# A change to a kernel

A Trainium2 kernel in raw Bass. Each change is traced through the code before it is run; then its result is given, and at the end why.

## The inputs

From the reference program:

~~~python
D_MODEL = 1024
BATCH = 1
SEQ = 512
DEPTH = 1
D_CONV = D_MODEL
CONV_WIDTH = 3
HEAD_DIM = 64
N_HEADS = D_MODEL // HEAD_DIM
N_KV_HEADS = N_HEADS // 8
GROUP = N_HEADS // N_KV_HEADS
WINDOW = 128
BLOCK = 128
N_BUCKETS = 32
MAX_DISTANCE = 128
D_FF = 4 * D_MODEL
EPS = 1e-6
NEG_INF = -1e30
Q_COLS = N_HEADS * HEAD_DIM
KV_COLS = N_KV_HEADS * HEAD_DIM
IN_COLS = 3 * D_CONV + Q_COLS + 2 * KV_COLS + 2 * D_MODEL
SPLITS = (D_CONV, 2 * D_CONV, 3 * D_CONV,
          3 * D_CONV + Q_COLS,
          3 * D_CONV + Q_COLS + KV_COLS,
          3 * D_CONV + Q_COLS + 2 * KV_COLS,
          3 * D_CONV + Q_COLS + 2 * KV_COLS + D_MODEL)
kernel_name = "hybrid_conv_swa_gated_block"
_drawn_inputs = setup_inputs
def setup_inputs(seed: int = 0) -> dict:
    key = jax.random.key(seed)
    ks = jax.random.split(key, 14)
    f32 = jnp.float32
    nrm = lambda k, shape, scale: jax.random.normal(k, shape, f32) * scale
    return {
        "x": nrm(ks[0], (BATCH, SEQ, D_MODEL), 1.0),
        "attn_norm_g": 1.0 + nrm(ks[1], (DEPTH, D_MODEL), 0.05),
        "w_in": nrm(ks[2], (DEPTH, D_MODEL, IN_COLS), D_MODEL ** -0.5),
        "conv_w": nrm(ks[3], (DEPTH, CONV_WIDTH, D_CONV), CONV_WIDTH ** -0.5),
        "w_conv_out": nrm(ks[4], (DEPTH, D_CONV, D_MODEL), D_CONV ** -0.5),
        "attn_sinks": nrm(ks[5], (DEPTH, N_HEADS), 0.5),
        "rel_bias": nrm(ks[6], (N_BUCKETS, N_HEADS), 0.5),
        "w_attn_out": nrm(ks[7], (DEPTH, Q_COLS, D_MODEL), Q_COLS ** -0.5),
        "w_o": nrm(ks[8], (DEPTH, D_MODEL, D_MODEL), D_MODEL ** -0.5),
        "mlp_norm_g": 1.0 + nrm(ks[9], (DEPTH, D_MODEL), 0.05),
        "w_up": nrm(ks[10], (DEPTH, D_MODEL, D_FF), D_MODEL ** -0.5),
        "w_down": nrm(ks[11], (DEPTH, D_FF, D_MODEL), D_FF ** -0.5),
        "final_norm_g": 1.0 + nrm(ks[12], (D_MODEL,), 0.05),
    }
def setup_inputs(seed=0):
    import zlib
    import numpy as np
    out = dict(_drawn_inputs(seed))
    spreads = {}
    factors = {'attn_sinks': 8.0}
    for name, (base, spread) in spreads.items():
        noise = np.random.default_rng([zlib.crc32(name.encode()), seed]).standard_normal(out[name].shape)
        drawn = base * np.exp(spread * noise) if base else spread * noise
        out[name] = __import__('jax').numpy.asarray(drawn.astype(out[name].dtype))
    for name, factor in factors.items():
        out[name] = (out[name] * factor).astype(out[name].dtype)
    return out
~~~

## The kernel

This version passes the check below. Parts that the changes do not touch are left out, as marked.

~~~python
from contextlib import ExitStack
import numpy as np
import concourse.bass as bass
from concourse import mybir
F32 = mybir.dt.float32
F32R = mybir.dt.float32r
ALU = mybir.AluOpType
ACT = mybir.ActivationFunctionType
P = 128
D = 1024
T = 512
KT = D // P
TB = T // P
HEADS, KV, HD = 16, 2, 64
# ... lines 15 to 18 left out
SCALE = HD ** -0.5
COL_B, COL_C, COL_X, COL_Q = 0, D, 2 * D, 3 * D
COL_KV = 4 * D
COL_GC = COL_KV + 2 * KV * HD
# ... lines 23 to 27 left out
STAGES = 13
# ... lines 29 to 76 left out
    before = [m for m in range(n) if slots[m] == slots[n]]
# ... lines 78 to 99 left out
def frees(engine, half, t):
    return sum(FREES[KINDS[x]][half] == engine for x in range(t + 1))
class Pass:
    def __init__(self, reg, first, end):
        self.reg, self.first, self.end = reg, first, end
# ... lines 105 to 117 left out
def build(nc, x, attn_norm_g, w_in, conv_w, w_conv_out, attn_sinks, rel_bias, w_attn_out, w_o,
          mlp_norm_g, w_up, w_down, final_norm_g, out):
    ctx = ExitStack()
    with ctx:
# ... lines 122 to 139 left out
        bias = place("bias", [P, HEADS, 2 * P])
        qs = place("qs", [P, KT, 2, P], F32R)
        khi = place("khi", [P, KV, T], F32R)
        vnat = place("vnat", [P, TB, KV * HD])
# ... lines 144 to 149 left out
        klo = place("klo", [P, KV, T], F32R)
        pr = place("pr", [P, 2, 4, 2 * P])
        pt = place("pt", [P, 2, 2, 4 * P], F32R)
        vs = place("vs", [P, 2, KV, 2, HD], F32R)
        pv_low = place("pv_low", [HD, T])
# ... lines 155 to 172 left out
        one, two = ([o + BUF * i for i in range(4)] for o in (one_at, two_at))
# ... lines 174 to 185 left out
        hs_at = [qa_at + 2 * BUF, qa_at + 3 * BUF, two[3], two_at + 4 * KV * T + 4 * 8 * 2 * P]
# ... lines 187 to 191 left out
        pr_at = two_at + 4 * KV * T
# ... lines 193 to 201 left out
        rbt = place("rbt", [HEADS, BUCKETS])
        rrow_at = top[0]
        prow = place("prow", [5 * KT, P])
        ext = place("ext", [HEADS, 3 * P])
        rrow = place("rrow", [P, T], offset=rrow_at)
        vdif = place("vdif", [P, TB - 1, KV * HD], offset=rrow_at)
        sink = place("sink", [P, HEADS])
# ... lines 209 to 222 left out
        bias_rows = nc.dram_tensor("bias_rows", (HEADS, 3 * P), F32)
        h_sums = nc.dram_tensor("h_sums", (4, 2, P, 8 * P), F32)
        pair = [ctx.enter_context(nc.psum_tensor(f"pair{i}", [P, 2, T], F32)) for i in range(4)]
        bank = [pair[i // 2][:, i % 2, :] for i in range(8)]
# ... lines 227 to 230 left out
        B_SC, B_PT, B_PV, B_VT = 2, 4, 6, 3
        B_KV, B_TILE = 2, 2
        Q_REGION = {N2: 0, M5: 2, M3: 2}
# ... lines 234 to 336 left out
        def rows_of(b):
            return slice(P * ((b + 2) % TB), P * ((b + 2) % TB) + P)
# ... lines 339 to 352 left out
        def block_values(n, kb):
            t = vnat[:, cols(n, 1), :] if kb else vdif[:, cols(n - 1, 1), :]
            return t.rearrange("p b (g d) -> p (b g) d", g=KV)
# ... lines 356 to 359 left out
        def _(sp):
# ... lines 361 to 403 left out
            band = bass.AP(bias_rows, 0, [[1, P], [3 * P, HEADS], [1, 2 * P]])
# ... lines 405 to 481 left out
        def _(pool):
# ... lines 483 to 491 left out
            pool.dma_start(sink[:, :], bass.AP(attn_sinks.tensor, 0, [[0, P], [1, HEADS]])).then_inc(table_in, 16)
# ... lines 493 to 502 left out
            for b in range(BUCKETS):
                dist = np.flatnonzero(bucket == b)
                m0, n = 2 * P - 1 - int(dist[-1]), len(dist)
                g.tensor_copy(ext[:, m0:m0 + n], rbt[:, b:b + 1].to_broadcast([HEADS, n])).then_inc(ext_step, 1)
# ... lines 507 to 517 left out
            pool.wait_ge(q_low, 5)
            add_q(N4, 1, 0, q_t4_in)
            store_sum(M5)
            store_sum(M7)
            store_sum(M3)
            def mask(n, qd):
                for part, done in enumerate((pt_hi, pt_ready)):
                    pool.wait_ge(done, 4 * n + qd + 1)
                    g.affine_select(out=pt[:, part, 0, :], in_=pt[:, part, 1, :], compare_op=ALU.is_ge, fill=0.0, base=-P,
                                    pattern=[[0, 4], [1, P]], channel_multiplier=1).then_inc(pt_masked, 1)
            def add_t3(s):
                pool.wait_ge(b12_in, 16 * s) if s else pool.wait_ge(t3_base, 16)
                if s == GA:
                    pool.wait_ge(hs_in[HS.index(M7)], 32)
                pool.dma_start(home_rows(home_of(s, "T3")), weights(s, 1, 1), accum_op=ALU.add).then_inc(t3_in, 16)
            pool.wait_ge(hs_out, 16 * 8)
            pool.dma_start(home_rows(home_of(GC, "T3")), weights(GC, 0, 1)).then_inc(t3_base, 16)
            def t1_first(s):
                pool.dma_start(home_rows(home_of(s, "T1")), weights(s, 0, 0)).then_inc(t1_base, 16)
            def t1_second(s):
                pool.wait_ge(t1_base, 16 * (s + 1))
                pool.dma_start(home_rows(home_of(s, "T1")), weights(s, 0, 1), accum_op=ALU.add).then_inc(t1_in, 16)
            for n in range(1, TB - 1):
                if n == 2:
                    add_t3(GC)
                for qd in range(QUADS):
                    mask(n, qd)
            mask(TB - 1, 0)
            wait_strip(pool, S_MIX + 10)
            t1_first(GC)
            t1_second(GC)
            for qd in range(1, QUADS):
                mask(TB - 1, qd)
            for s in range(GA, STAGES):
                add_t3(s)
                if s == WO:
                    pool.wait_ge(s_lo, part_no(AO, M7) + 1)
                else:
                    wait_used(pool, s - 1, M1 if s == AO else M7)
                t1_first(s)
                t1_second(s)
            def gain(b):
                pool.wait_ge(ss3_ready, b + 1)
                ch = early(b)
                r = res[:, b, 512 * ch:512 * ch + 512]
                g.tensor_tensor(r, r, gfin[:, 512 * ch:512 * ch + 512], ALU.mult).then_inc(gained, 1)
            pool.wait_ge(gfin_in, 16)
            gain(0)
            gain(1)
        N_ZEROED = 1
        @block.tensor
        def _(pe):
            mm = nc.tensor.matmul
            def transposed_strip(s, step, it, t, tstep, rhs, hooks={}):
                first = first_of(it)
                w = wgt[weight_slot(s + step * first)][:, :, :].rearrange("p c (k n) -> p c k n", k=KT)
                quarters = [(j, e) for j in range(2) for e in range(2)]
                for q, (j, e) in enumerate(quarters):
                    if e == 0 and t + tstep * first > 0:
                        who = FREES[KINDS[t - 1 + tstep * first]][j]
                        wait(pe, (free_act if who == "A" else free_dve)[j],
                             at(lambda v: frees(who, j, v), t - 1, tstep, it))
                    if j == 0:
                        wait(pe, lo_ready, at(lambda v: 2 * v + e + 1, s, step, it))
                    for k in range(4 * e, 4 * e + 4):
                        half = cols(j * P, P)
                        wh, wl = w[:, 0, k, half], w[:, 1, k, half]
                        mm(bank[j][:, :], wh, rhs[:, 0, k, :], start=(k == 0), stop=False)
                        mm(bank[j][:, :], wh, rhs[:, 1, k, :], start=False, stop=False)
                        last = mm(bank[j][:, :], wl, rhs[:, 0, k, :], start=False, stop=(k == KT - 1))
                    if e == 1:
                        last.then_inc(half_ready[j], 1)
                    for f in hooks.get(q, ()):
                        f()
            def scores(n, qd):
                if qd == 0:
                    pe.wait_ge(free_dve[1], 1)
                    wait(pe, qs_ready, 2 * n + 2)
                wait(pe, logits, 4 * n + qd)
                kbs, lo = keys_of(n)
                keys = cols((n + kbs[0] - 1) * P, len(kbs) * P)
                for i in range(4):
                    head = 4 * qd + i
# ... lines 601 to 608 stand in the diff
                wait(pe, pt_ready, 4 * n + qd)
                for i in range(4):
                    c = 2 * (i % 2) + i // 2
                    last = nc.tensor.transpose(bank[B_PT][:, c * P:(c + 1) * P], pr[:, qd % 2, i, P:2 * P], ident[:, :])
                last.then_inc(t_ready, 1)
            def values(n, qd):
                wait(pe, pt_ready, 4 * n + (qd + 1))
                if qd == 0:
                    wait(pe, vs_ready, n + 1)
                wait(pe, pv_out, 4 * n + qd)
                kg = qd // 2
                steps = [(kb, part) for kb in reversed(keys_of(n)[0]) for part in range(2)]
                for e, (kb, part) in enumerate(steps):
                    if e == 2:
                        wait(pe, pt_masked, 8 * n + (2 * qd - 6))
                    last = mm(bank[B_PV][:, :], vs[:, kb, kg, :, :].rearrange("p a d -> p (a d)"), pt[:, part, kb, :],
                              start=(e == 0), stop=(e == len(steps) - 1))
                last.then_inc(pv_ready, 1)
            def tile_place(k):
                return bank[B_TILE + k % 4][:, 2 * P * (k // 4):2 * P * (k // 4) + 2 * P]
            def x_transposes(b):
                pe.wait_ge(xn_ready, b + 1)
                for n in range(4):
                    for k in (n, n + 4):
                        last = nc.tensor.transpose(tile_place(k)[:, P * (b % 2):P * (b % 2) + P],
                                                   xn[:, b, k * P:(k + 1) * P], ident[:, :])
                    if b % 2:
                        last.then_inc(xt_ready, 1)
            def idle_transposes(n):
                for _ in range(n):
                    nc.tensor.transpose(bank[KT - 2][:, 3 * P:T], ident[:, :], ident[:, :])
            pe.wait_ge(ident_step, 3)
            idle_transposes(25)
            pe.wait_ge(rows_in, 16 * 3)
            nc.tensor.transpose(bank[KT - 1][:, T - 5 * KT:T], prow[:, :], ident[0:5 * KT, 0:5 * KT]).then_inc(par_t, 1)
            x_transposes(0)
            x_transposes(1)
            idle_transposes(4)
            def q_product(i, between={}):
                at_ = Q_ORDER.index(i)
                whi, wlo = (t[:, :].rearrange("p (k n) -> p k n", k=4) for t in (q_hi[at_ % 2], q_lo[i]))
                if i in HS:
                    ahi, alo = hs_hi[HS.index(i)][:, :, :], hs_lo[HS.index(i)][:, :, :]
                else:
                    ahi, alo = (four_of(h[:, part, :, :], *{M1: (0, 0), N2: (0, 1), N4: (1, 1)}[i]) for part in range(2))
                acc = four(Q_REGION.get(i, 3))
                for kind in range(3):
                    w, a_ = ((whi, ahi), (whi, alo), (wlo, ahi))[kind]
                    early_ = i in (M1, N2)
                    if early_ and kind < 2:
                        order = [(k, f) for k in range(4) for f in range(4)]
                    elif early_:
                        order = [(k, f) for e in range(2) for f in range(4) for k in (2 * e, 2 * e + 1)]
                    else:
                        by_k = i in (M6, M5) and kind == 0
                        order = [(k, f) for k in range(4) for f in range(4)] if by_k else \
                            [(k, f) for f in range(4) for k in range(4)]
                        if kind == 0:
                            pe.wait_ge(q_high, {M6: 7, M5: 9}.get(i, at_ + 7))
                        elif kind == 2:
                            pe.wait_ge(q_low, at_ + 3)
                        if i in HS:
                            if kind == 0:
                                pe.wait_ge(hs_split, H_HIGHS[i] + 1)
                            elif kind == 1:
                                pe.wait_ge(hs_ready, H_SUMS[i] + 1)
                    seen = 0
                    for k, f in order:
                        if i in (M6, M5) and kind == 0 and (k, f) == (2, 0):
                            pe.wait_ge(q_high, {M6: 8, M5: 10}[i])
                        if early_ and k + 1 > seen:
                            seen = k + 1
                            if kind == 0:
                                pe.wait_ge(h_hi, 4 * at_ + k + 1)
                                pe.wait_ge(q_high, k + 1 if i == M1 else 4 + k // 2 + 1)
                            elif kind == 1:
                                pe.wait_ge(h_ready, 4 * at_ + k + 1)
                            elif k % 2 == 0:
                                pe.wait_ge(q_low, 2 * at_ + k // 2 + 1)
                        last = mm(acc[:, f, :], w[:, k, f * P:(f + 1) * P], a_[:, k, :],
                                  start=(i in (M1, N2, M5) and kind == 0 and k == 0 and f % 2 == 0),
                                  stop=(kind == 2 and k == 3), skip_group_check=True)
                        if kind == 2 and k == 3 and f % 2 == 1:
                            last.then_inc(q_prod, 1)
                    if kind in between:
                        between[kind]()
            def late_transposes():
                pe.wait_ge(h_ready, 8)
                x_transposes(2)
                x_transposes(3)
            def kv_strip():
                w = wgt[weight_slot(S_KV)][:, :, :].rearrange("p c (k n) -> p c k n", k=KT)
                for j in range(2):
                    if j:
                        pe.wait_ge(wide, 4)
                    for at_, k in enumerate(KV_ORDER):
                        if j == 0:
                            pe.wait_ge(lo_ready, k // 4 + 1)
                            pe.wait_ge(h_ready, 8 + max(LATE_TILES.index(k), 1) + 1)
                        half = cols((1 - j) * P, P)
                        wh, wl = w[:, 0, k, half], w[:, 1, k, half]
                        first, end = at_ == 0, at_ == KT - 1
                        acc = bank[B_KV + j][:, :]
                        mm(acc, wh, h[:, 0, k, :], start=first, stop=False)
                        mm(acc, wh, h[:, 1, k, :], start=False, stop=False)
                        last = mm(acc, wl, h[:, 0, k, :], start=False, stop=end)
                    last.then_inc(half_ready[j], 1)
            q_product(M1)
            q_product(N2, {0: late_transposes})
            kv_strip()
            pe.wait_ge(q_c11_base, 1)
            def value_transposes():
                pe.wait_ge(free_act[0], 1)
                pe.wait_ge(free_dve[1], 1)
                for b in range(TB):
                    last = nc.tensor.transpose(bank[B_VT][:, b * P:(b + 1) * P], ty[:, 1, b * P:(b + 1) * P],
                                               ident[:, :])
                last.then_inc(vt_done, 1)
            q_product(M6)
            q_product(M5)
            pe.wait_ge(q_c12_base, 1)
            q_product(M7)
            value_transposes()
            pe.wait_ge(q_c22_base, 1)
            q_product(M3)
            pe.wait_ge(q_c22, 1)
            q_product(N4)
            pe.wait_ge(q_c11, 1)
            def mixer_block(n, it, before):
                def on(f, m, qd):
                    return lambda: f(m, qd)
                prev = before is not None
                transposed_strip(S_MIX, 3, it, S_MIX, 3, h, hooks={
                    1: [on(values, before, 2)] if prev else [],
                    2: [on(scores, n, 0)] + ([on(transpose_probs, before, 3)] if prev else [])})
                transposed_strip(S_MIX + 1, 3, it, S_MIX + 1, 3, h, hooks={
                    0: ([on(values, before, 3)] if prev else []) + [on(scores, n, 1)],
                    2: [on(transpose_probs, n, 0)],
                    3: [on(scores, n, 2)]})
                transposed_strip(S_MIX + 2, 3, it, S_MIX + 2, 3, h, hooks={
                    0: [on(values, n, 0)],
                    1: [on(transpose_probs, n, 1)],
                    2: [on(scores, n, 3)],
# ... lines 752 to 759 stand in the diff
                        last = nc.tensor.transpose(four(r)[:, k, b * P:(b + 1) * P],
                                                   res[:, 2 * i + b, 512 * j + k * P:512 * j + (k + 1) * P], ident[:, :])
                last.then_inc(rt_ready, 1)
            def mixed_transposes(at_, r):
                i, j = CORNERS[at_]
                pe.wait_ge(mix_done, at_ + 1)
                pe.wait_ge(mix_ready, at_) if at_ in (1, 2) else None
                for k in range(4):
                    for b in range(2):
                        c = P * (k % 2)
                        last = nc.tensor.transpose(four(r)[:, k, b * P:(b + 1) * P],
                                                   four_of(mixed, i, j)[:, 2 * b + k // 2, c:c + P], ident[:, :])
                last.then_inc(mix_t, 1)
            def row_transposes():
                pe.wait_ge(rbc_ready, 1)
                pe.wait_ge(h2_raw, 12)
                for b in range(TB):
                    last = nc.tensor.transpose(bank[7][:, b * P:(b + 1) * P], rbc[:, b, :], ident[:, :])
                last.then_inc(rrow_t, 1)
            def weight_parts(s, i):
                n = unit(s, i)
                thi = high[n % 2][:, :].rearrange("p (k n) -> p k n", k=4)
                tlo = home_lo[home_of(s, MOVING[i])][:, :].rearrange("p (k n) -> p k n", k=4)
                return n, thi, tlo
            def up_product(s, i, fresh, between=None):
                n, whi, wlo = weight_parts(s, i)
                acc = four(region(s, i))
                ahi, alo = h2_hi[i], h2_lo[i]
                for kind in range(3):
                    if kind == 0:
                        pe.wait_ge(m_hi, n + 1)
                        if s == WO + 1:
                            pe.wait_ge(h2_split, i + 1)
                    elif kind == 1:
                        if s == WO + 1:
                            pe.wait_ge(h2_ready, i + 1)
                    else:
                        pe.wait_ge(m_lo, n + 1)
                    w, a_ = ((whi, ahi), (whi, alo), (wlo, ahi))[kind]
                    for f in range(4):
                        for k in range(4):
                            last = mm(acc[:, f, :], w[:, k, f * P:(f + 1) * P], a_[:, k, :],
                                      start=(fresh and kind == 0 and k == 0 and f % 2 == 0),
                                      stop=(kind == 2 and k == 3), skip_group_check=True)
                        if kind == 2 and f % 2 == 1:
                            last.then_inc(prod, 1)
                    if between and kind == between[0]:
                        between[1]()
            def product(s, i, fresh, between={}):
                n, thi, tlo = weight_parts(s, i)
                if s < CO:
                    shi, slo = gate_part(i)
                else:
                    shi, slo = s_hi_tile[slot_of(s, i)], s_lo_tile[slot_of(s, i)]
                parts = [(shi, thi), (slo, thi), (shi, tlo)]
                order = [(b, kind) for b in range(2) for kind in range(3)] if by_blocks(s, i) else \
                    [(b, kind) for kind in range(3) for b in range(2)]
                if seeded(s) and i == N2:
                    order = [(0, 0), (0, 1), (1, 0), (1, 1), (0, 2), (1, 2)]
                for at_, (b, kind) in enumerate(order):
                    if n == 0 and kind == 0:
                        pe.wait_ge(free_dve[b], frees("D", b, S_OUT - 1))
                    if s == WO and i == N2 and kind == 0:
                        pe.wait_ge(o_seeded, b + 1)
                    if seeded(s) and i == N2 and kind == 0:
                        pe.wait_ge(copied, copied_no(s, 1)) if b else pe.wait_ge(half_copied, s)
                    if b == 0:
                        if kind == 0:
                            pe.wait_ge(m_hi, n + 1)
                            if s >= CO:
                                pe.wait_ge(s_hi, part_no(s, i) + 1)
                            elif i in HS:
                                pe.wait_ge(hs_in[HS.index(i)], 32)
                        elif kind == 1:
                            if s >= CO:
                                pe.wait_ge(s_lo, part_no(s, i) + 1)
                        else:
                            pe.wait_ge(m_lo, n + 1)
                    a_, w = parts[kind]
                    for k in range(4):
                        last = mm(pair[region(s, i)][:, b, :], a_[:, k, b * P:(b + 1) * P], w[:, k, :],
                                  start=(fresh and kind == 0 and k == 0), stop=(kind == 2 and k == 3),
                                  skip_group_check=True)
                    if kind == 2:
                        last.then_inc(prod, 1)
# ... lines 845 to 937 left out
        def _(act):
# ... lines 939 to 985 left out
            def tile_of(k):
                return bank[B_TILE + k % 4][:, 2 * P * (k // 4):2 * P * (k // 4) + 2 * P]
            def tile_high(half, at_, k):
                act.wait_ge(xt_ready, 4 * half + k % 4 + 1)
                a(h[:, 0, k, cols(2 * P * half, 2 * P)], tile_of(k), ACT.Copy, scale=pcol[:, g1 + k:g1 + k + 1]
# ... lines 991 to 1032 left out
            a(ty[:, 1, :], bank[B_KV][:, :], ACT.Copy).then_inc(free_act[0], 1)
# ... lines 1034 to 1041 left out
            for kg in range(KV):
                for up in range(2):
                    a(khi[HD * up:HD * up + HD, kg, :], bank[B_KV + 1][HD * kg:HD * kg + HD, :], ACT.Copy,
# ... lines 1045 to 1054 left out
            def stage_queries(n):
# ... lines 1056 to 1058 left out
                for par in range(2):
                    half = slice(HD * par, HD * par + HD)
                    a(qs[half, :, par, ::-1], qa[half, :, cols(n * P, P)], ACT.Copy).then_inc(qs_hi, 1)
            def stage_values(n):
# ... lines 1063 to 1065 left out
                for kb in keys_of(n)[0]:
                    last = a(vs[:, kb, :, 0, :], block_values(n, kb), ACT.Copy)
                last.then_inc(vs_hi, 1)
# ... lines 1069 to 1074 left out
            def probs_hi(n, qd):
                wait(act, pv_ready, 4 * n + qd)
                wait(act, t_ready, 4 * n + (qd + 1))
                a(pt[:, 0, 1, :], bank[B_PT][:, :], ACT.Copy).then_inc(pt_hi, 1)
            def lo_share(n, qd):
                wait(act, pv_ready, 4 * n + (qd + 1))
                a(pv_low[:, :], bank[B_PV][HD:2 * HD, :], ACT.Copy).then_inc(low_out, 1)
# ... lines 1082 to 1095 left out
            def mixer_block(n, it, before):
                if before is not None:
                    probs_hi(before, 2)
                stage_queries(n)
                hi_chunks(S_MIX + 1, 3, it)
                if before is not None:
                    lo_share(before, 2)
                for j in range(2):
                    act.wait_ge(half_ready[j], at(lambda v: v + 1, S_MIX, 3, it))
                    a(ta[:, j, :], bank[j][:, :], ACT.Copy).then_inc(free_act[j], 1)
                    if j == 0 and before is not None:
                        probs_hi(before, 3)
                hi_chunks(S_MIX + 2, 3, it)
                if before is not None:
                    lo_share(before, 3)
                exponentials(n, 0)
                stage_values(n)
                exponentials(n, 1)
                if before is None:
                    act.wait_ge(hs_out, 16 * 8)
                probs_hi(n, 0)
                if it == TB - 1:
                    high_part(GC, M1)
                else:
                    hi_chunks(S_MIX + 3, 3, it)
                exponentials(n, 2)
                lo_share(n, 0)
                probs_hi(n, 1)
                if it == TB - 1:
                    high_part(GC, N2)
                lo_share(n, 1)
                exponentials(n, 3)
            mixer_block(0, 0, None)
            with act.Fori(1, TB - 1) as n:
                mixer_block(n, Pass(n, 1, TB - 1), n - 1)
            mixer_block(TB - 1, TB - 1, TB - 2)
# ... lines 1132 to 1320 left out
            for s in range(WO + 1, STAGES, 2):
# ... lines 1322 to 1345 left out
                if first:
                    act.wait_ge(rrow_t, 1)
                    a(rrow[:, :], bank[7], ACT.Copy).then_inc(rrow_ready, 1)
# ... lines 1349 to 1408 left out
        def _(dve):
# ... lines 1410 to 1432 left out
            def tile_of(k):
                return bank[B_TILE + k % 4][:, 2 * P * (k // 4):2 * P * (k // 4) + 2 * P]
# ... lines 1435 to 1438 left out
            def tile_low(half, at_, k):
                if half:
# ... lines 1441 to 1445 left out
                t = cols(2 * P * half, 2 * P)
# ... lines 1447 to 1453 left out
            v.tensor_copy(pcol[:, :], bank[KT - 1][:, T - 5 * KT:T]).then_inc(par_ready, 1)
# ... lines 1455 to 1476 left out
            def step_done(n):
                dve.wait_ge(hs_step, n)
            def h_s3():
                dve.wait_ge(wide, 6)
                v.tensor_tensor(hs_part[:, :, :], h_part(0, 0, 0), four_of(qa, 1, 0), ALU.subtract).then_inc(hs_step, 1)
                step_done(1)
                v.tensor_tensor(hs_sum[0][:, :, :], hs_part[:, :, :], h_part(1, 0, 0), ALU.add).then_inc(hs_step, 1)
            def h_s2():
                step_done(2)
                dve.wait_ge(wide, 8)
                v.scalar_tensor_tensor(out=hs_sum[1][:, :, :], in0=four_of(qa, 1, 1), scalar=-1.0, in1=hs_sum[0][:, :, :],
                                       op0=ALU.mult, op1=ALU.subtract).then_inc(hs_step, 1)
            def h_s1():
                step_done(3)
                v.tensor_tensor(hs_sum[2][:, :, :], h_part(0, 0, 0), hs_sum[1][:, :, :], ALU.add).then_inc(hs_step, 1)
                step_done(4)
                v.tensor_tensor(hs_sum[2][:, :, :], hs_sum[2][:, :, :], h_part(1, 0, 0), ALU.add).then_inc(hs_step, 1)
            def h_s4():
                step_done(3)
                v.tensor_tensor(hs_sum[3][:, :, :], h_part(0, 0, 1), hs_sum[1][:, :, :], ALU.add).then_inc(hs_step, 1)
                step_done(6)
                v.tensor_tensor(hs_sum[3][:, :, :], hs_sum[3][:, :, :], h_part(1, 0, 1), ALU.add).then_inc(hs_step, 1)
            def sum_low(i):
                dve.wait_ge(hs_split, H_HIGHS[i] + 1)
                k = HS.index(i)
                v.tensor_tensor(hs_lo[k][:, :, :], hs_sum[k][:, :, :], f32(hs_hi[k][:, :, :]), ALU.subtract
                                ).then_inc(hs_ready, 1)
            def q_sum_t2():
                dve.wait_ge(q_t3_in, 16)
                for e in range(2):
                    c = cols(1024 * e, 1024)
                    v.tensor_tensor(q_raw[M6][:, c], q_raw[M1][:, c], q_raw[M7][:, c], ALU.add).then_inc(q_t2, 1)
            def q_add(i, j, of, base, done, op):
                dve.wait_ge(base, 1)
                dve.wait_ge(q_prod, 2 * Q_ORDER.index(of) + 2)
                c = four_of(qa, i, j)
                v.tensor_tensor(c, c, four(Q_REGION.get(of, 3)), op).then_inc(done, 1)
            h_s3()
            h_s2()
            q_sum_t2()
            sum_low(M6)
            h_s1()
            q_low_part(M6)
            sum_low(M5)
            q_add(0, 0, N2, q_c11_base, q_c11, ALU.add)
            q_low_part(M5)
            sum_low(M7)
            q_low_part(M7)
            h_s4()
            for kg in range(KV):
                src = slice(HD * kg, HD * kg + HD)
                dve.wait_ge(k_hi, 2 * kg + 2)
                for up in range(2):
                    i = v.scalar_tensor_tensor(out=klo[HD * up:HD * up + HD, kg, :], in0=bank[B_KV + 1][src, :],
                                               scalar=SCALE, in1=f32(khi[src, kg, :]), op0=ALU.mult,
                                               op1=ALU.subtract)
            i.then_inc(free_dve[1], 1)
            sum_low(M3)
            q_low_part(M3)
            q_add(1, 1, M7, q_c22_base, q_c22, ALU.subtract)
            dve.wait_ge(vt_done, 1)
            v.tensor_copy(vnat[:, :, :], bank[B_VT][:, :].rearrange("p (b n) -> p b n", b=TB)).then_inc(v_ready, 1)
            q_low_part(N4)
            q_add(0, 1, M3, q_c12_base, q_c12, ALU.add)
            lo_chunks(S_MIX)
            def stage_queries(n):
                for par in range(2):
                    half, other = slice(HD * par, HD * par + HD), slice(HD - HD * par, 2 * HD - HD * par)
                    wait(dve, qs_hi, 2 * n + (par + 1))
                    v.tensor_tensor(qs[other, :, par, ::-1], qa[half, :, cols(n * P, P)], f32(qs[half, :, par, ::-1]),
                                    ALU.subtract).then_inc(qs_ready, 1)
            def stage_values(n):
                wait(dve, vs_hi, n + 1)
                for kb in keys_of(n)[0]:
                    i = v.tensor_tensor(vs[:, kb, :, 1, :], block_values(n, kb), f32(vs[:, kb, :, 0, :]), ALU.subtract)
                i.then_inc(vs_ready, 1)
            def add_bias(n, qd):
                wait_apart(dve, qk_ready, 4 * n + (qd + 1))
                _, lo = keys_of(n)
                for i in range(4):
                    head = 4 * qd + i
                    i_ = v.tensor_tensor_reduce(
                        out=pr[:, qd % 2, i, lo:2 * P],
                        in0=bank[B_SC + i // 2][:, 256 * (i % 2) + lo:256 * (i % 2) + 256],
                        in1=bias[:, head, lo:2 * P], scale=1.0, scalar=sink[:, head:head + 1], op0=ALU.add,
                        op1=ALU.max, accum_out=top_m[:, qd % 2, i:i + 1])
                i_.then_inc(logits, 1)
                wait(dve, logits, 4 * n + (qd + 1))
                v.tensor_scalar(neg_m[:, qd % 2, :], top_m[:, qd % 2, :], -1.0, None, ALU.mult)
                i_ = v.tensor_tensor(snk_d[:, qd % 2, :], sink[:, 4 * qd:4 * qd + 4], top_m[:, qd % 2, :], ALU.subtract)
                if lo == 0:
                    own = pr[:, qd % 2, :, P:2 * P]
                    i_ = v.tensor_tensor(own, own, pr[:, qd % 2, :, 0:P], ALU.max)
                i_.then_inc(shift_ready, 1)
            def normalise(n, qd):
                s = qd % 2
                wait(dve, exp_ready, 4 * n + (qd + 1))
                v.tensor_tensor(tot[:, s, :], den[:, s, :], snk_d[:, s, :], ALU.add).then_inc(tot_ready, 1)
                wait(dve, tot_ready, 4 * n + (qd + 1))
                v.reciprocal(rec[:, s, :], tot[:, s, :]).then_inc(rec_ready, 1)
                wait(dve, rec_ready, 4 * n + (qd + 1))
                for i in range(4):
                    w = pr[:, s, i, P:2 * P]
                    i_ = v.tensor_scalar(w, w, rec[:, s, i:i + 1], None, ALU.mult)
                i_.then_inc(p_ready, 1)
            def probs_lo(n, qd):
                wait(dve, pt_hi, 4 * n + (qd + 1))
                v.tensor_tensor(pt[:, 1, 1, :], bank[B_PT][:, :], f32(pt[:, 0, 1, :]), ALU.subtract).then_inc(pt_ready, 1)
            def attention_out(n, qd):
                wait_apart(dve, low_out, 4 * n + (qd + 1))
                for par in range(2):
                    hi, lo = (t[0:HD, 256 * par:256 * par + 256].rearrange("p (a n) -> p a n", a=2)[:, :, ::-1]
                              for t in (bank[B_PV], pv_low))
                    i = v.tensor_tensor(qa[HD * par:HD * par + HD, 2 * qd:2 * qd + 2, cols(n * P, P)], hi, lo, ALU.add)
                i.then_inc(pv_out, 1)
            def conv(n, it, j):
                dve.wait_ge(half_ready[j], at(lambda w: w + 1, S_MIX + 1, 3, it))
                dve.wait_ge(free_act[j], at(lambda w: frees("A", j, w), S_MIX, 3, it))
                v.tensor_tensor(tz[:, j, 2:T + 2], bank[j][:, :], ta[:, j, :], ALU.mult).then_inc(free_dve[j], 1)
                dve.wait_ge(free_dve[j], at(lambda w: frees("D", j, w), S_MIX + 1, 3, it))
                def tap(i):
                    return pcol[:, cols(n * 2 + (j + (2 + i) * KT), 1)]
                v.tensor_scalar(ty[:, j, :], tz[:, j, 2:T + 2], tap(2), None, ALU.mult).then_inc(conv1, 1)
                for i in (1, 0):
                    dve.wait_ge(conv1, n * 6 + (3 * j + 2 - i))
                    v.scalar_tensor_tensor(out=ty[:, j, :], in0=tz[:, j, i:T + i], scalar=tap(i), in1=ty[:, j, :],
                                           op0=ALU.mult, op1=ALU.add).then_inc(conv1, 1)
            def conv_gate(n, it, j):
                dve.wait_ge(half_ready[j], at(lambda w: w + 1, S_MIX + 2, 3, it))
                wait(dve, conv1, n * 6 + (3 * j + 3))
                v.tensor_tensor(y[:, cols(n * 2 + j, 1), :], bank[j][:, :].rearrange("p (a n) -> p a n", a=1),
                                ty[:, j:j + 1, :], ALU.mult).then_inc(free_dve[j], 1)
            def sum_t2(s):
                if s == WO:
                    dve.wait_ge(s_lo, part_no(AO, N4) + 1)
                elif s:
                    wait_used(dve, s - 1, M6)
                dve.wait_ge(b11_in, 16 * (s + 1))
                dve.wait_ge(t3_in, 16 * (s + 1))
                t2, b11, t3 = (home_raw[home_of(s, n)][:, :] for n in ("T2", "B11", "T3"))
                v.tensor_tensor(t2, b11, t3, ALU.add).then_inc(t_sum, 1)
            def sum_t4(s):
                if s == GC:
                    wait_strip(dve, S_OUT - 1)
                elif s == GA:
                    wait_used(dve, GC, M1)
                elif s < WO:
                    wait_used(dve, s - 1, N4)
                elif s == WO:
                    dve.wait_ge(s_lo, part_no(CO, N4) + 1)
                elif s > WO + 1:
                    wait_used(dve, s - 2, N4)
                dve.wait_ge(b21_in, 16 * (s + 1))
                dve.wait_ge(t_sum, 2 * s + 1)
                t4, b21, t2 = (home_raw[home_of(s, n)][:, :] for n in ("T4", "B21", "T2"))
                v.tensor_tensor(t4, b21, t2, ALU.add).then_inc(t_sum, 1)
            def low_part(s, i):
                n, home = unit(s, i), home_of(s, MOVING[i])
                dve.wait_ge(m_hi, n + 1)
                v.tensor_tensor(home_lo[home][:, :], home_raw[home][:, :], f32(high[n % 2][:, :]),
                                ALU.subtract).then_inc(m_lo, 1)
            def mixer_block(n, it, before):
                first = before is None
                if not first:
                    probs_lo(before, 2)
                    normalise(before, 3)
                stage_queries(n)
                lo_chunks(S_MIX + 1, 3, it)
                if not first:
                    attention_out(before, 2)
                add_bias(n, 0)
                if not first:
                    probs_lo(before, 3)
                lo_chunks(S_MIX + 2, 3, it)
                if not first:
                    attention_out(before, 3)
                add_bias(n, 1)
                normalise(n, 0)
                stage_values(n)
                conv(n, it, 0)
                probs_lo(n, 0)
                conv(n, it, 1)
                normalise(n, 1)
                add_bias(n, 2)
                if it == TB - 1:
                    sum_t2(GC)
                    low_part(GC, M1)
                else:
                    lo_chunks(S_MIX + 3, 3, it)
                attention_out(n, 0)
                if first:
                    dve.wait_ge(hs_out, 16 * 8)
                conv_gate(n, it, 0)
                probs_lo(n, 1)
                normalise(n, 2)
                add_bias(n, 3)
                conv_gate(n, it, 1)
                attention_out(n, 1)
# ... lines 1675 to 1679 left out
            mixer_block(0, 0, None)
            with dve.Fori(1, TB - 1) as n:
                mixer_block(n, Pass(n, 1, TB - 1), n - 1)
            mixer_block(TB - 1, TB - 1, TB - 2)
# ... lines 1684 to 1953 left out
            for s in range(WO + 1, STAGES, 2):
                last = s + 2 > STAGES - 1
# ... lines 1956 to 1985 left out
                if last:
                    drain(s + 1, 1, 0, 0, N2, ALU.add)
                more = 1 if last else 0
# ... lines 1989 to 1998 left out
                if last:
# ... lines 2000 to 2002 left out
                if last:
# ... lines 2004 to 2041 left out
~~~

## The check

Each version is built for the chip and then run in the instruction-level simulator with its race detector on. The run must end, and the outputs must be finite and agree with the reference within bounds. A version can fail by a data race, a semaphore race, a deadlock, NaN or inf, wrong values, a read of memory that it has not written, or a refusal by the build. The simulator fills memory that was never written with NaN and refuses most reads of bytes that still belong to an earlier tile.

## Change 1, to the kernel above

~~~diff
--- before.py
+++ after.py
@@ -601,8 +601,13 @@
                     acc = bank[B_SC + i // 2][:, 256 * (i % 2) + lo:256 * (i % 2) + 256]
                     q = qs[:, head // 2, head % 2, :]
                     kg = head // (HEADS // KV)
-                    mm(acc, q, khi[:, kg, keys], start=True, stop=False)
-                    last = mm(acc, q, klo[:, kg, keys], start=False, stop=True)
+                    mm(acc, q, khi[:, kg, keys], start=(i % 2 == 0), stop=False, skip_group_check=True)
+                for i in (0, 3, 2, 1):
+                    head = 4 * qd + i
+                    acc = bank[B_SC + i // 2][:, 256 * (i % 2) + lo:256 * (i % 2) + 256]
+                    half = slice(HD * (i % 2), HD * (i % 2) + HD)
+                    last = mm(acc, qs[half, head // 2, head % 2, :], klo[half, head // (HEADS // KV), keys],
+                              start=False, stop=True, skip_group_check=True)
                 last.then_inc(qk_ready, 1)
             def transpose_probs(n, qd):
                 wait(pe, p_ready, 4 * n + (qd + 1))
@@ -752,8 +757,8 @@
                     3: [on(values, n, 1), on(transpose_probs, n, 2)]})
             mixer_block(0, 0, None)
             mixer_block(1, 1, 0)
-            with pe.Fori(2, TB) as n:
-                mixer_block(n, Pass(n, 2, TB), n - 1)
+            for n in range(2, TB):
+                mixer_block(n, n, n - 1)
             def residual_transposes(i, j, r):
                 for k in range(4):
                     for b in range(2):
~~~

### Trace

1. Hunks in order.
   - Hunk 1a, `scores`: the high matmul of head i takes `start=(i % 2 == 0)` and `skip_group_check=True`. Banks are `B_SC + i // 2`, so 2 and 3; operands are qs and khi.
   - Hunk 1b: the low matmuls move to a second loop in order 0, 3, 2, 1 and contract only the rows `half` of qs and klo. `last`, which carries the qk_ready increment, becomes the low matmul of i=1.
   - Hunk 2: the PE's `pe.Fori(2, TB)` becomes a Python loop over n=2 and n=3, with `it` an int.

2. Do the halved rows keep the value? The ScalarE line `a(qs[half, :, par, ::-1], qa[half, ...])` puts the high part of parity par on rows 64·par to 64·par+63. The VectorE line writes `qs[other, :, par, ::-1]` with the remainder. For i=1, head % 2 is 1 and `half` is 64..127, which holds q_high. khi and klo are filled for both values of `up`, so each row half holds the keys of each kg. The high matmul over 128 rows still gives (qh+ql)·kh. The low one now gives qh·kl instead of (qh+ql)·kl. The lost ql·kl is a product of two rounding remainders, second order. The values hold.

3. Does `start` only on even i spoil an accumulation? For qd=0, n=1, lo=0:
   - i=0 starts bank 2, clearing its bits over all 128 partitions, and writes columns 0..255. i=1 has no start; its columns 256..511 have clear bits, so it overwrites and sets them.
   - i=2 and i=3 do the same in bank 3.
   - All four low matmuls find set bits and add.

   For n=0, keys are 128 wide if lo=P: the columns are 128..255 and 384..511, and the same pattern holds. The Trainium skill's PSUM page gives exactly this idiom: first_mm only on the first matmul in the bank, with disjoint columns for later groups. No other PE write falls between, because `scores` runs as one hook.

4. Are new reads ordered after their writers? `wait(pe, qs_ready, 2 * n + 2)` at qd=0 covers both rows of qs, and `pe.wait_ge(free_dve[1], 1)` follows the last klo write. The range of klo columns is the same `keys`. Reads are a subset of the earlier ones. Banks 2 and 3 are rewritten only after `wait(pe, logits, 4 * n + qd)`, so VectorE has left them.

5. Are the operands legal? The stationary `qs[half, ...]` is 64 rows by 128 columns, and the moving `klo[half, ...]` starts on the same partition, 0 or 64. Both are F32R, and the output starts at partition 0. The row positions match.

6. Is one increment on `last` enough? The issue order is four high matmuls, then 0, 3, 2, 1, with the increment on 1. The tensor engine page states that matmuls start and end in program order even when tiled, so a count on the final one covers the other three. One increment per (n, qd) remains, so `wait_apart(dve, qk_ready, 4 * n + (qd + 1))` keeps its arithmetic.

7. Hunk 2, run by hand. n=2 calls `mixer_block(2, 2, 1)` and n=3 calls `mixer_block(3, 3, 2)`.
   - Ints already pass through `at`, `wait`, `first_of` and `keys_of` on this engine for n=0 and n=1.
   - For n=2, qd=0, the mask wait is 16+0-6=10. Pool has by then given 8 for n=1 plus 2 for (2,0), which is 10.
   - For n=3, qd=3, it is 24+6-6=24, against three blocks of 8.
   - n=3 has `before`=2, so `values(2, 2)` and `values(2, 3)` still run. ScalarE and VectorE already unroll their block 3.

   The bodies of `at` and `first_of` are left out; nothing printed contradicts their int path. No semaphore is reset by the printed PE loop.

8. Does the split contraction let PE matmuls overlap in PSUM? Before, all score matmuls used 128 rows, hence the full array. Now the low ones are row tiles:
   - i=0: rows 0..63, bank 2, columns 0..255
   - i=3: rows 64..127, bank 3, columns 256..511
   - i=2: rows 0..63, bank 3, columns 0..255
   - i=1: rows 64..127, bank 2, columns 256..511

   Matmuls of different row groups run concurrently, starting about 4 ns apart. Pair 0 and 3 use different banks, and so do 2 and 1.

9. What of 3 followed by 2? They sit on different row tiles and both write bank 3, in all four quadrants. i=2 needs only the row group that i=0 used, so it may start when i=0 has streamed, while i=3, which began after i=0, is still writing. No wait or full-array matmul stands between them. The PSUM page says different row tiles may not access one bank at the same time, that software must order them, and that such writes into one bank × quadrant raise the collision error. Disjoint columns do not help, since the rule goes by bank and quadrant. Start-order and end-order (step 6) do not make the two intervals disjoint.

10. Other neighbours: the high matmul of i=3 before low 0 uses all rows, so it cannot run beside a tile. After low 1, the next PE work printed uses other banks or waits. Bank 2's pair 0 and 1 is separated by i=2, which shares 0's row group, so 1 meets 0 less plausibly.

11. Weighing: arithmetic, bits, semaphores and the unrolled loop all close. The clearest open fault is the unordered 3-then-2 pair in bank 3, present at every (n, qd) from the first call. The overlap is short, and how finely the check follows row tiles is not shown, which leaves real room for a pass. The forecast is a PSUM bank conflict between two row tiles, met first in `scores(0, 0)`.

Verdict before the run: it fails with a data race (chance of passing: 46 in 100).

### Result

The version failed with a data race.

~~~text
PsumBankConflict: PSUM bank conflict (core 0): PE WRITE(pair1) and the earlier PE WRITE(pair1) both use PSUM bank 3, partitions 0-31, and nothing orders them: the earlier instruction is PE instruction #492 and engine PE is only synchronized with PE instructions through #450. PSUM collision: two Tensor Engine matmuls from different row tiles (stationary operands at SBUF partitions 64 and 0, tiling mode 64x128) write the same PSUM bank quadrant (partitions 0-127 and 0-127) without ordering. The PE array runs different row tiles of one tiling mode concurrently; on trn2 this is NRT error 1004 (PSUM_COLLISION) at 4 or more fp32 columns per matmul and silently wrong sums at 1-2 columns.
Prior Instruction I-1183 :  PE Matmult out=[dt.float32@pair1_set+896:[[1024, 128], [1, 128]]] in=[dt.float32r@klo_68_set+65536:[[1024, 64], [1, 128]], dt.float32r@qs_61_set+131456:[[2048, 64], [1, 128]]] start_tensor_calc=False stop_tensor_calc=True tile_size=(64, 128) tile_position=(64, 0) 
Current Instruction I-1184 :  PE Matmult out=[dt.float32@pair1_set+640:[[1024, 128], [1, 128]]] in=[dt.float32r@klo_68_set:[[1024, 64], [1, 128]], dt.float32r@qs_61_set+256:[[2048, 64], [1, 128]]] start_tensor_calc=False stop_tensor_calc=True tile_size=(64, 128) tile_position=(0, 0) 
~~~

## Trying a fix

Step 9 found it: instruction #492 is i=3's low matmul (row 64, `pair1_set+896`), I-1184 is i=2's (row 0, `+640`), both bank 3. Each row tile needs its own bank: place by parity, with start flags and `add_bias` following; reordering alone still mixes tiles.

~~~diff
--- before.py
+++ after.py
@@ -599,11 +599,11 @@
                 for i in range(4):
                     head = 4 * qd + i
-                    acc = bank[B_SC + i // 2][:, 256 * (i % 2) + lo:256 * (i % 2) + 256]
+                    acc = bank[B_SC + i % 2][:, 256 * (i // 2) + lo:256 * (i // 2) + 256]
                     q = qs[:, head // 2, head % 2, :]
                     kg = head // (HEADS // KV)
-                    mm(acc, q, khi[:, kg, keys], start=(i % 2 == 0), stop=False, skip_group_check=True)
+                    mm(acc, q, khi[:, kg, keys], start=(i < 2), stop=False, skip_group_check=True)
                 for i in (0, 3, 2, 1):
                     head = 4 * qd + i
-                    acc = bank[B_SC + i // 2][:, 256 * (i % 2) + lo:256 * (i % 2) + 256]
+                    acc = bank[B_SC + i % 2][:, 256 * (i // 2) + lo:256 * (i // 2) + 256]
                     half = slice(HD * (i % 2), HD * (i % 2) + HD)
                     last = mm(acc, qs[half, head // 2, head % 2, :], klo[half, head // (HEADS // KV), keys],
@@ -1563,5 +1563,5 @@
                     i_ = v.tensor_tensor_reduce(
                         out=pr[:, qd % 2, i, lo:2 * P],
-                        in0=bank[B_SC + i // 2][:, 256 * (i % 2) + lo:256 * (i % 2) + 256],
+                        in0=bank[B_SC + i % 2][:, 256 * (i // 2) + lo:256 * (i // 2) + 256],
                         in1=bias[:, head, lo:2 * P], scale=1.0, scalar=sink[:, head:head + 1], op0=ALU.add,
                         op1=ALU.max, accum_out=top_m[:, qd % 2, i:i + 1])
~~~

Row tile 0 now writes only bank 2 and row tile 64 only bank 3. Heads i=0 and i=1 start the banks; i=2 and i=3 overwrite clear columns, and all four low matmuls add. Semaphore counts stay. The risk is a left-out reader of the score banks that still expects the old placement, or a fault hidden in later use of the unrolled loop; the printed `add_bias` appears to be the only reader, so a pass is likely. Chance of passing: 87 in 100.

The patched version passed the check.

The pass confirms that the parity placement, the new start flags and the matching reads in `add_bias` work together, and that no further fault that the check can see stood behind the conflict; it was not run on a chip. The patch cures the fault: the two row tiles of the low matmuls no longer share a bank. It adds no wait and gives up no part of the change. That `add_bias` is the only reader rests on left-out lines too.

## Why change 1 failed

The Trainium skill's PSUM page gives the deciding rule, and the message repeats it: different row tiles of one tiling mode may not write one bank × quadrant unordered. Before the change each score matmul contracted all 128 rows, so no row tiles arose in `scores`.

A chip would be exposed too: with 128 fp32 columns per matmul the page gives error 1004. Not run on a chip.

The trace in hindsight. Steps 8 and 9 decided it, and they hold: step 9 names the pair, the bank, the quadrants and the missing order. The columns of step 3 for lo=P, 128 and 384, match the two offsets of the message after taking off 512.

The failing run settles step 11's doubt whether the check follows row tiles: it does, by the stationary operand's start partition and the tiling mode. The first block is confirmed as the place, since the writes are 128 columns wide. Step 10's remark on heads 0 and 1 in bank 2 stays a guess: the failing run stopped earlier, and the patched version no longer has that pair in one bank. Step 7 rested partly on the left-out bodies of `at` and `first_of`; the patched version passed with the unrolled loop in place.

To carry over. When a change cuts a matmul's contraction to part of the rows, list each matmul's row tile and tiling mode beside its PSUM bank and quadrants: two different row tiles of one tiling mode with no ordering between them must not write the same bank × quadrant, even at disjoint columns.
